# A change to a kernel

A Trainium2 kernel in raw Bass. Each change is traced through the code before it is run; then its result is given, and at the end why.

## The inputs

From the reference program:

~~~python
D_MODEL = 1024
BATCH = 1
SEQ = 256
DEPTH = 2
CHUNK = 64
Q_BLOCK = 128
MEM_LEN = 256
A_HEADS = 8
A_HEAD_DIM = 64
A_LEFT_CHUNKS = 8
A_BAND = (A_LEFT_CHUNKS + 1) * CHUNK
A_REL_MIN = -(CHUNK - 1)
A_REL_MAX = 256
A_REL_SIZE = A_REL_MAX - A_REL_MIN + 1
B_HEADS = 8
B_Q_LORA = 384
B_KV_LORA = 256
B_NOPE = 64
B_ROPE = 32
B_V = 64
ROPE_BASE = 10000.0
C_HEADS = 8
C_HEAD_DIM = 64
N_BRANCHES = 3
BRANCH_WIDTH = 512
A_COLS = 3 * A_HEADS * A_HEAD_DIM
B_COLS = B_Q_LORA + B_KV_LORA + B_ROPE
C_COLS = 3 * C_HEADS * C_HEAD_DIM
GATE_COLS = N_BRANCHES * D_MODEL
IN_COLS = A_COLS + B_COLS + C_COLS + C_HEADS + GATE_COLS
XA_HEADS = 4
XA_HEAD_DIM = 128
FFN_HIDDEN = ((8 * D_MODEL // 3 + 255) // 256) * 256
LN_EPS = 1e-5
RMS_EPS = 1e-6
CTX_LEN = 256
GRID_W = 64
A_WIDTH = 512
A_GROUPS = 4
CHUNK_2 = 128
B_QK_DIM = 64
B_V_DIM = 2 * B_QK_DIM
B_WIDTH = B_HEADS * B_V_DIM
QK_COLS = 2 * B_HEADS * B_QK_DIM
ROPE_THETA = 10000.0
C_WIDTH = 512
CONV_W = 3
N_BRANCH = 3
A_U = 0
def setup_inputs(seed=0):
    out = dict(first_inputs(seed))
    for name, value in second_inputs(seed + 1).items():
        if name != "x":
            out[name + "_2"] = value
    return out
def setup_inputs(seed=0):
    import zlib
    import numpy as np
    out = dict(_drawn_inputs(seed))
    spreads = {}
    factors = {'b_gate': 8.0,
     'b_q_norm': 8.0,
     'b_kv_norm': 8.0,
     'norm1_g_2': 4.497,
     'norm2_g_2': 18.791,
     'sgu_ln_g_2': 49.944,
     'sgu_b_2': 49.648,
     'q_norm_g_2': 29.551,
     'k_norm_g_2': 34.774,
     'lam_q1_2': 3.299,
     'lam_k1_2': 200.0,
     'lam_q2_2': 6.346,
     'lam_k2_2': 200.0,
     'subln_g_2': 200.0,
     'ffn_conv_b_2': 20.447}
    for name, (base, spread) in spreads.items():
        noise = np.random.default_rng([zlib.crc32(name.encode()), seed]).standard_normal(out[name].shape)
        drawn = base * np.exp(spread * noise) if base else spread * noise
        out[name] = __import__('jax').numpy.asarray(drawn.astype(out[name].dtype))
    for name, factor in factors.items():
        out[name] = (out[name] * factor).astype(out[name].dtype)
    return out
~~~

## The kernel

This version passes the check below. Parts that the changes do not touch are left out, as marked.

~~~python
from collections import Counter
from contextlib import ExitStack
import numpy as np
import concourse.bass as bass
from concourse import mybir
F32, F32R, I32, BF16 = mybir.dt.float32, mybir.dt.float32r, mybir.dt.int32, mybir.dt.bfloat16
ALU, ACT, AX = mybir.AluOpType, mybir.ActivationFunctionType, mybir.AxisListType
P, D, T, L = 128, 1024, 256, 2
KD = D // P
CH = 512
SLOTS, UNIT = 4, 1024
FFN = 2816
# ... lines 13 to 19 left out
QL, KVL, NH = 384, 256, 8
QK_COL, V_COL, CIN_COL, GATE2_COL = 1024, 3072, 4096, 5632
SW = 384
HEADS = 3 * NH
P1 = dict(ln_mix_g=0, ln_mix_b=8, ln_xa_g=16, ln_xa_b=24, ln_ffn_g=32, ln_ffn_b=40, b_gate=48, q_norm=72, kv_norm=75, forget=77)
NP1 = 78
P2 = dict(norm1=0, norm2=8, sgu_g=16, q_g=20, k_g=21, sub_g=22, conv=23, ffn_conv=35, ada_b=211)
# ... lines 27 to 34 stand in the diff
TMP, LAT, KR, LSQ, FT = 56, 60, 65, 66, 60
MERGED, MEM = 40, 48
XK, XV, XQ, LNSQ = 0, 4, 8, 16
LATB = 11
HALVES, QUARTERS = (0, 4), (0, 2, 4, 6)
Q2, K2, VL, VC, YB, MG, GB, S2 = 0, 8, 24, 32, 40, 48, 56, 64
# ... lines 41 to 66 left out
def stream(v):
    units = []
# ... lines 69 to 81 left out
    for l in range(L):
# ... lines 83 to 96 left out
        for part in (1, 0):
# ... lines 98 to 109 left out
        first = len(units)
# ... lines 111 to 117 left out
            chunk(ada, c * CH)
        ffn_units(chunk, unit, paired["ffn_w_gu"][l], v["ffn_w_down"][l])
# ... lines 120 to 126 stand in the diff
        branch = (v["w_br_a_2"][l], v["w_br_b_2"][l], v["w_br_c_2"][l])
        def gate(n, d):
            chunk(w_in, GATE2_COL + n * D + d * CH)
# ... lines 130 to 149 left out
class Count:
    def __init__(self):
        self.seen = Counter()
    def next(self, sem, n=1, view=""):
        self.seen[(sem.name, view)] += n
        return self.seen[(sem.name, view)]
    def ahead(self, sem, n=1, view=""):
        return self.seen[(sem.name, view)] + n
    def skip(self, sem, n=1, view=""):
        self.seen[(sem.name, view)] += n
def run(steps):
    for _ in steps:
        pass
# ... lines 163 to 165 left out
def build(nc, a, n_units, n_first, n_dve):
    with ExitStack() as ctx:
# ... lines 168 to 172 left out
        br_hi, br_lo = sb("br_hi", 16 * T, F32R), sb("br_lo", 16 * T, F32R)
# ... lines 174 to 177 left out
        probs = sb("probs", 4 * CH)
        ytok = sb("ytok", 4 * T)
        c1, c2 = sb("c1", NC1), sb("c2", NC2 + 4)
# ... lines 181 to 185 left out
        small = sb("small", 256)
# ... lines 187 to 189 left out
        lin = ctx.enter_context(nc.psum_tensor("lin", [P, 2, 2 * CH], F32))
        aux = ctx.enter_context(nc.psum_tensor("aux", [P, 4, CH], F32))
        def sem(name):
            return ctx.enter_context(nc.semaphore(name))
# ... lines 194 to 199 left out
        inputs_ready = sem("inputs_ready")
# ... lines 201 to 225 left out
        ya_ready, yb_ready, yc_ready = sem("ya_ready"), sem("yb_ready"), sem("yc_ready")
# ... lines 227 to 255 left out
        sgu_in = sem("sgu_in")
        sgu_mm = sem("sgu_mm")
# ... lines 258 to 267 stand in the diff
        mod_trans = sem("mod_trans")
        kv_sent = sem("kv_sent")
# ... lines 270 to 272 left out
        sgu_landed = sem("sgu_landed")
# ... lines 274 to 290 left out
        lin_free = [sem(f"lin_free{i}") for i in range(2)]
        def zt(i, n=1):
            return Z[:, i * T:(i + n) * T]
        def three(ap, n):
            return ap.rearrange("p (n t) -> p n t", n=n)
        def over(ap, n, parts=P):
            return ap.unsqueeze(1).to_broadcast([parts, n, T])
# ... lines 298 to 301 left out
        def wide_aux(h):
            return aux[:, 2 * h:2 * h + 2, :].rearrange("p a b -> p (a b)")
        def stat(step, kind, n=2):
            c = 128 + 16 * (step % 2) + dict(max=0, minus=4, total=8, ratio=12)[kind]
            return small[:, c:c + n]
# ... lines 307 to 314 stand in the diff
            r, j = 64 * m, K2 + 2 * h
# ... lines 316 to 322 stand in the diff
            return Z[:, c:c + P]
        def score(g):
# ... lines 325 to 342 left out
        def _(sp):
            t = Count()
            for dst, src, sem in ((x[:, :], a["x_t"], x_landed), (silc[:, :], a["c_pair"], c_landed), (par2_all[:, :], a["par2"], par_landed),
                                  (par1_all[:, :], a["par1"], par_landed), (c2[:, :], a["const2"], const_landed),
                                  (c1[:, :], a["const1"], const_landed)):
                sp.dma_start(dst, src).then_inc(sem, 16)
# ... lines 349 to 367 left out
        def _(pe):
            t = Count()
            n = [0]
            ident, ones = c1[:, 0:128], c1[:, 128:256]
            def tile(buf, i, n=1):
                return buf[:, i * T:(i + n) * T]
# ... lines 374 to 385 left out
            def feature_units(p, kn=KD, kper=2, base=0, src=None, width=CH, tiles=((0, P), (P, P), (2 * P, P), (3 * P, P)), fresh=(),
                              after=()):
                xh, xl = src or (in_hi, in_lo)
                pe.wait_ge(lin_free[p], t.next(lin_free[p]))
                for k0 in range(0, kn, kper):
                    if k0 in fresh:
                        pe.wait_ge(inputs_ready, t.next(inputs_ready))
# ... lines 393 to 402 left out
            def feature_chunk(*args, **kw):
                run(feature_units(*args, **kw))
            def token_product(out, xh, xl, wh, wl, start, stop):
# ... lines 406 to 415 stand in the diff
                        for tt in range(2):
                            s = slice(k * T + tt * P, k * T + (tt + 1) * P)
                            mm = token_product(lin[:, p, tt * CH:(tt + 1) * CH], xh[:, s], xl[:, s], wh[:, w], wl[:, w],
                                               k == 0, k == KD - 1)
                    mm.then_inc(units_used, 1)
                    if k0 // 2 in after:
                        after[k0 // 2]()
                    yield
            def token_chunk(*args, **kw):
                run(token_units(*args, **kw))
# ... lines 426 to 444 left out
            def mixer_out():
                for k in range(KD - 2):
                    if k in (0, KD // 2):
                        pe.wait_ge(inputs_ready, t.next(inputs_ready))
# ... lines 449 to 500 left out
            def modulation_units(p, middle=None, o=0):
                if o == 0:
                    pe.wait_ge(lin_free[p], t.next(lin_free[p]))
# ... lines 504 to 650 left out
            def first_layer(l):
# ... lines 652 to 674 left out
                pe.wait_ge(inputs_ready, t.next(inputs_ready))
# ... lines 676 to 698 left out
                pe.wait_ge(lin_free[0], t.next(lin_free[0]))
                pe.wait_ge(lin_free[1], t.next(lin_free[1]))
# ... lines 701 to 708 left out
                after = {1: norm_columns}
# ... lines 710 to 714 left out
            def norm_with_modulation():
                first, second = modulation_units(1), modulation_units(1, o=CH)
# ... lines 717 to 732 left out
            def keep_busy(count):
                for _ in range(count):
                    pe.matmul(aux[:, 1, :].rearrange("p (n t) -> p n t", n=8), zero_w[:, 0:1].to_broadcast([P, P]),
                              zero_w[:, :].unsqueeze(1).to_broadcast([P, 8, 64]), start=True, stop=True, skip_group_check=True)
            def rms():
# ... lines 738 to 773 stand in the diff
                    for i in range(2):
                        c = g % 2 * T + i * P
# ... lines 776 to 790 left out
            def diff_values(n, kts):
                h, tt = divmod(n, 2)
                if tt == 0 and t.ahead(yb_taken, 0):
                    pe.wait_ge(yb_taken, t.ahead(yb_taken, 0))
# ... lines 795 to 820 left out
            def second_layer(kts, rotate, start, stored=False):
                def first_scores():
                    pe.wait_ge(qk_done, t.ahead(qk_done, 0))
                    if stored:
                        pe.wait_ge(kv_landed, t.next(kv_landed, 32))
# ... lines 826 to 840 stand in the diff
                    advance(fill, DIFF_BEFORE_T[n])
                    diff_transposes(n, kts)
# ... lines 843 to 860 left out
            def normed_chunk():
                rms()
                feature_chunk(0, fresh=QUARTERS)
            def latent_sums():
# ... lines 865 to 873 stand in the diff
        @block.scalar
        def _(act):
            t = Count()
            n = [0]
            def hi_part():
                i = n[0]
                n[0] += 1
                if i < n_units:
                    s = i % SLOTS
                    act.wait_ge(landed[s], t.next(landed[s], 16))
                    act.wait_ge(units_used, i + 1)
                    act.activation(whi[s][:, :], raw[s][:, :], ACT.Copy).then_inc(hi_ready, 1)
            def hi_parts(count):
                for _ in range(count):
                    hi_part()
            def units_done():
                act.wait_ge(units_used, n[0])
            def units(count):
                for _ in range(count):
                    hi_part()
                    yield
            def evacuate(p, count, dst, src=None, func=ACT.Copy, scale=1.0):
                hi_parts(count)
                units_done()
                act.activation(dst, lin[:, p, :] if src is None else src, func, scale=scale).then_inc(lin_free[p], 1)
            def input_hi(dst, src):
                act.wait_ge(x_ready, t.next(x_ready))
                act.activation(dst, src, ACT.Copy).then_inc(x_hi, 1)
            def root(dst, src, done, scale, e):
                act.activation(dst, src, ACT.Sqrt, bias=eps[0:dst.shape[0], e:e + 1], scale=scale).then_inc(done, 1)
# ... lines 904 to 915 left out
            def latent_square(q):
                act.activation(zt(MG + 2 * q, 2), x[:, quarter(q)], ACT.Square).then_inc(sq_ready, 1)
# ... lines 918 to 922 left out
            def transposed(n):
                act.wait_ge(trans_done, t.next(trans_done))
                act.activation(probs_tr[:, 0:n], aux[:, 2, 0:n], ACT.Copy).then_inc(pt_ready, 1)
            def output_hi(tile, count):
                act.wait_ge(pv_done, t.next(pv_done, count))
                act.activation(br_hi[:, tile * T:(tile + 1) * T], aux[:, 3, 0:T], ACT.Copy).then_inc(y_hi, 1)
            def modulation_units(p, o=0):
# ... lines 930 to 932 left out
                act.activation(ytok[0:4, o:o + CH], lin[0:4, p, o:o + CH], ACT.Copy).then_inc(mod_row, 1)
                yield
            def gate_units(p, br, d):
# ... lines 936 to 941 left out
                i.then_inc(lin_free[p], 1)
# ... lines 943 to 1012 left out
            def first_layer(l):
# ... lines 1014 to 1048 left out
                last = l == L - 1
# ... lines 1050 to 1082 left out
            def norm_with_modulation(split=True):
                act.preload_act_table(ACT.Sqrt)
                first, second = modulation_units(1), modulation_units(1, CH)
# ... lines 1086 to 1097 left out
            def ffn(conv, context_norm=False):
                def hidden(j, units):
# ... lines 1100 to 1110 left out
                    act.activation(br_hi[:, b * CH:(b + 1) * CH], zt(base + 12 + 2 * p, 2), ACT.Copy).then_inc(hid_hi, 1)
# ... lines 1112 to 1122 left out
            def rms(x, fresh=False, then=None):
                act.preload_act_table(ACT.Sqrt)
                for q in range(4):
                    if fresh:
                        if q == 2:
                            hi_part()
                        act.wait_ge(resid2, t.next(resid2))
                    act.activation(zt(MG + 2 * q, 2), x[:, quarter(q)], ACT.Square).then_inc(sq_ready, 1)
                norm_root(0, 1)
                if then:
# ... lines 1133 to 1158 stand in the diff
                    s = aux[:, m, 0:kts * P]
                    act.activation(s, s, ACT.Exp, bias=stat(n, "minus")[:, m:m + 1], scale=query_scale(n)[:, m:m + 1], accum_out=stat(n, "total")[:, m:m + 1])
                act.drain().then_inc(exp_done, 1)
            def gates_out(p, dst):
                units_done()
                act.activation(dst, lin[:, p, :], ACT.Sigmoid).then_inc(lin_free[p], 1)
                act.drain().then_inc(gate_ready, 1)
            def second_fill():
# ... lines 1167 to 1172 left out
                for i in range(4):
# ... lines 1174 to 1179 left out
                    gates_out(1, zt(S2 + 4 * (i % 2), 4))
                    yield
                    yield from units(2)
# ... lines 1183 to 1189 stand in the diff
                    act.dma_start(zt(VC, 8), a["kv_store"][:, 8 * T:16 * T]).then_inc(kv_landed, 16)
                if normed is not None:
                    rms(x, normed, ACT.Gelu_apprx_tanh)
                evacuate(0, 4, zt(GB, 4), func=ACT.Gelu_apprx_tanh)
                evacuate(1, 4, zt(GB + 4, 4), func=ACT.Gelu_apprx_tanh)
                act.drain().then_inc(gelu_ready, 1)
# ... lines 1196 to 1208 stand in the diff
                diff_exps(0, kts)
                evacuate(1, 1, zt(v + 4, 4))
# ... lines 1211 to 1223 left out
                act.activation(small[:, 176:192], small[:, 160:176], ACT.Sqrt, scale=2.0 ** -16).then_inc(yb_std, 1)
                hi_parts(3)
                gates_out(1, zt(GB, 4))
                for h in range(2):
                    act.wait_ge(yb_trans, t.next(yb_trans))
                    act.activation(br_hi[:, (4 + 4 * h) * T:(8 + 4 * h) * T], wide_aux(h), ACT.Copy,
                                   scale=small[:, 20:21]).then_inc(yb_hi, 1)
# ... lines 1231 to 1240 left out
            for p in range(2):
                act.sem_inc(lin_free[p], 1)
# ... lines 1243 to 1246 left out
            act.activation(c4[:, :, 0:2], c2v, ACT.Copy).then_inc(silu_hi, 1)
            act.dma_start(ytok[:, 0:T].bitcast(I32), a["positions"].to_broadcast([P, T])).then_inc(pos_landed, 16)
# ... lines 1249 to 1252 left out
            act.activation(rope_t[64:128, :], probs[64:128, 0:T], ACT.Sin).then_inc(rope_sin, 1)
            for l in range(L):
                first_layer(l)
# ... lines 1256 to 1270 stand in the diff
                hi_part()
                quarter_hi(q, scaled(q))
            evacuate(1, 1, zt(VL + 4, 4))
            quarter_hi(3, scaled(3))
            act.drain().then_inc(kv_copied, 1)
            act.wait_ge(qk_done, 6)
            act.dma_start(a["kv_store"][:, 0:8 * T].rearrange("p (n t) -> p n t", n=8),
                          zt(K2, 16).rearrange("p (n s t) -> p n s t", n=8, s=2)[:, :, 0]).then_inc(kv_sent, 16)
            act.wait_ge(kv_copied, 1)
            act.dma_start(a["kv_store"][:, 8 * T:16 * T], zt(VL, 8)).then_inc(kv_sent, 16)
# ... lines 1281 to 1283 left out
        def _(dve):
# ... lines 1285 to 1287 left out
            def copy(dst, src):
                return dve.tensor_scalar(dst, src, 1.0, None, ALU.mult)
            def tt_(dst, a0, b0, op):
                return dve.tensor_tensor(dst, a0, b0, op)
            def lo_part():
                i = n[0]
                n[0] += 1
                if i < n_dve:
                    s = i % SLOTS
                    dve.wait_ge(hi_ready, i + 1)
                    tt_(wlo[s][:, :], raw[s][:, :], whi[s][:, :].bitcast(F32), ALU.subtract).then_inc(lo_dve, 1)
            def units(count):
                for _ in range(count):
                    lo_part()
                    yield
            def lo_parts(count):
                run(units(count))
            def units_done():
                dve.wait_ge(units_used, n[0])
# ... lines 1307 to 1312 left out
            def par2(name, l, k=0, count=1):
                c = l * NP2 + P2[name] + k
                return par2_all[:, c:c + count]
            def input_lo(dst, src, hi):
                dve.wait_ge(x_hi, t.next(x_hi))
                tt_(dst, src, hi.bitcast(F32), ALU.subtract).then_inc(inputs_ready, 1)
# ... lines 1319 to 1336 left out
            def residual(src, free=None):
                for h in range(2):
                    for q in quarters_done(2 * h):
                        i = dve.scalar_tensor_tensor(x[:, quarter(q)], x[:, quarter(q)], ALPHA, src(q), ALU.mult, ALU.add)
                        if free and q % 2:
                            i.then_inc(free[h], 1)
                        settle().then_inc(resid_ready, 1)
            def centre():
                dve.wait_ge(mean_ready, t.next(mean_ready))
                for q in range(4):
                    tt_(three(x[:, quarter(q)], 2), three(x[:, quarter(q)], 2), over(mean_out, 2), ALU.subtract).then_inc(centred, 1)
            def inverse_std():
                dve.wait_ge(std_ready, t.next(std_ready))
                dve.reciprocal(token_inverse, token_std).then_inc(inverse_ready, 1)
# ... lines 1351 to 1396 left out
            def latent_norm(l):
                dve.wait_ge(std_ready, t.next(std_ready))
                inv = lin[:, 0, CH:CH + 2 * T]
# ... lines 1400 to 1489 left out
            def first_layer(l):
# ... lines 1491 to 1540 left out
                last = l == L - 1
# ... lines 1542 to 1551 left out
            def norm_with_modulation(l, name, chunks, split=True):
# ... lines 1553 to 1558 left out
                for i, c in enumerate(chunks):
                    rows = l * 96 + c * 8
                    last = tt_(mods_all[:, rows:rows + 8].rearrange("p (t s) -> p t s", s=2),
# ... lines 1562 to 1610 left out
            def ffn(l, conv, context_norm=False):
                def hidden(j, count):
                    p, b = j % 2, j % 3
                    if conv:
# ... lines 1615 to 1625 left out
                        for c in range(4):
                            last = dve.scalar_tensor_tensor(o[c][:, 0:T - 1], u[c][:, 1:T], w[c][:, 2:3], o[c][:, 0:T - 1],
                                                            ALU.mult, ALU.add)
                        last.then_inc(lin_free[p], 1)
# ... lines 1630 to 1637 left out
                    tt_(h, zt(base + 8 + 2 * p, 2), value, ALU.mult).then_inc(hid_f32, 1)
                    if conv:
                        settle()
                    else:
                        settle().then_inc(lin_free[p], 1)
# ... lines 1643 to 1655 left out
                if context_norm:
                    for q in range(4):
                        quarter_lo(q, ctx_scaled[:, quarter(q)])
            def layer_params(l, stream):
                copy(mod[:, :], mods_all[:, :].rearrange("p (t s) -> p t s", s=2)[:, l * 48:(l + 1) * 48, stream])
                dve.tensor_scalar(qk_gain[:, 0:1], par2("q_g", l), 64 ** -0.5, None, ALU.mult)
                copy(qk_gain[:, 1:2], par2("k_g", l))
                settle()
                for i, (sc, g) in enumerate(((8, "norm1"), (32, "norm2"))):
                    dve.scalar_tensor_tensor(mscale[:, 8 * i:8 * i + 8], mod[:, sc:sc + 8], 1.0, par2(g, l, 0, 8), ALU.add, ALU.mult)
                settle()
            def psum_lo(h, p):
# ... lines 1668 to 1682 left out
            def gated_residual(x, gate):
                for h in range(2):
                    for q in quarters_done(2 * h):
                        for k in (2 * q, 2 * q + 1):
                            xs = x[:, k * T:(k + 1) * T]
# ... lines 1688 to 1722 stand in the diff
                    if tap == 0:
                        i = dve.tensor_scalar(o, u, w, None, ALU.mult)
                    elif tap == 1:
# ... lines 1726 to 1728 left out
                if tap == 2:
                    i.then_inc(lin_free[1], 1)
                settle()
            def second_fill(l):
# ... lines 1733 to 1749 left out
                for i in range(4):
# ... lines 1751 to 1753 left out
                    if i == 0:
                        dve.wait_ge(x_hi, t.next(x_hi))
                        s = slice(12 * T, 16 * T)
                        tt_(br_lo[:, s], lin[:, 0, :], br_hi[:, s].bitcast(F32), ALU.subtract).then_inc(lin_free[0], 1)
# ... lines 1758 to 1765 left out
                    if i < 2:
                        tt_(out, lin[:, 0, :], gate, ALU.mult).then_inc(lin_free[0], 1)
                    else:
                        tt_(lin[:, 0, :], lin[:, 0, :], gate, ALU.mult)
                        settle()
                        tt_(out, lin[:, 0, :], out, ALU.add).then_inc(lin_free[0], 1)
                    settle()
                    yield
            def diff_heads(l, kts):
# ... lines 1775 to 1781 left out
                def combine(n):
# ... lines 1783 to 1790 left out
                    dve.scalar_tensor_tensor(p, aux[:, 1, 0:kts * P], ratio[:, 1:2], p, ALU.mult, ALU.add).then_inc(probs_ready, 1)
# ... lines 1792 to 1812 left out
            def second_layer(l, x, kts, rotate):
                dve.wait_ge(sgu_landed, t.next(sgu_landed, 48))
                lam0, lam1 = c2[:, NC2 + 2 * l:NC2 + 2 * l + 1], c2[:, NC2 + 2 * l + 1:NC2 + 2 * l + 2]
                lam = zt(S2 + 4)
                tt_(probs[:, 0:P], lam[:, 0:P], lam[:, P:2 * P], ALU.mult)
# ... lines 1818 to 1823 stand in the diff
                    dve.bn_stats(small[:, 28 + 6 * tt:34 + 6 * tt], zt(GB + 4 + 2 * tt, 2))
                settle()
# ... lines 1826 to 1831 left out
                for tt in range(2):
                    vt = zt(GB + 4 + 2 * tt, 2)
                    last = dve.tensor_scalar(vt, vt, small[:, 40 + 2 * tt:41 + 2 * tt], small[:, 14 + tt:15 + tt],
                                             ALU.subtract, ALU.mult)
                last.then_inc(sgu_in, 1)
# ... lines 1837 to 1844 left out
                def gating_lo():
                    dve.wait_ge(x_hi, t.next(x_hi))
# ... lines 1847 to 1854 stand in the diff
                tt_(small[:, 22:23], small[:, 19:20], small[:, 18:19], ALU.subtract)
                settle()
# ... lines 1857 to 1865 left out
                dve.tensor_scalar(var, var, 2.0 ** 10 / P, RMS_EPS, ALU.mult, ALU.add).then_inc(yb_sum, 1)
# ... lines 1867 to 1883 left out
                for d in range(2):
# ... lines 1885 to 1892 left out
                    settle().then_inc(lin_free[p], 1)
# ... lines 1894 to 1908 left out
            tt_(c4[:, :, 2:4], c2v, c4[:, :, 0:2].bitcast(F32), ALU.subtract).then_inc(silu_lo, 1)
# ... lines 1910 to 1913 left out
            ang, turns, r = probs[rows, T:2 * T], probs[rows, 2 * T:3 * T], probs[rows, 0:T]
# ... lines 1915 to 1933 left out
            dve.tensor_scalar(r, r, column["turn"], 3.1415925, ALU.add, ALU.min)
# ... lines 1935 to 1942 left out
            second_layer(0, context, 2, False)
            layer_params(1, 1)
# ... lines 1945 to 1951 stand in the diff
            dve.wait_ge(kv_copied, 1)
# ... lines 1953 to 1956 left out
            settle().then_inc(out_ready, 1)
# ... lines 1958 to 1964 stand in the diff
    q, k = np.arange(T).reshape(2, P, 1), np.arange(T).reshape(1, 1, T)
# ... lines 1966 to 1972 left out
    c1[64:128, C1["quarter"]] = np.repeat([0.25, 0.0], 2 * half)
    c1[64:128, C1["turn"]] = np.repeat([0.25 * 6.283185307179586, 0.0], 2 * half)
# ... lines 1975 to 1988 stand in the diff
    return c1, c2
# ... lines 1990 to 1994 left out
def kernel(**inputs):
# ... lines 1996 to 2000 left out
    c1, c2 = shape_constants()
    one = [tiles(v[n]) for n in ("ln_mix_g", "ln_mix_b", "ln_xa_g", "ln_xa_b", "ln_ffn_g", "ln_ffn_b")]
    gate = tiles(v["b_gate"]).reshape(L, 3, P, 2, 4).transpose(0, 2, 3, 1, 4).reshape(L, P, 24)
    forget = np.pad(v["b_forget"], ((0, 0), (0, P - NH)))[:, :, None]
    par1 = np.concatenate(one + [gate, tiles(v["b_q_norm"]), tiles(v["b_kv_norm"]), forget], -1)
# ... lines 2006 to 2012 stand in the diff
    data = dict(
        x_t=feature_major(v["x"]), ctx_t=feature_major(v["ctx_2"]), mem_t=feature_major(v["mem"]),
        positions=v["positions"], const1=c1, const2=c2, wstream=weights,
        par1=par1.transpose(1, 0, 2).reshape(P, L * NP1), par2=par2.transpose(1, 0, 2).reshape(P, L * NP2),
# ... lines 2017 to 2023 stand in the diff
            for n, w in data.items()}
    args["out"] = nc.dram_tensor("out_x", (P, KD * T), F32, kind="ExternalOutput").ap()
    args["kv_store"] = nc.dram_tensor("kv_store", (P, 16 * T), F32, kind="Internal").ap()
# ... lines 2027 to 2030 left out
~~~

## The check

Each version is built for the chip and then run in the instruction-level simulator with its race detector on. The run must end, and the outputs must be finite and agree with the reference within bounds. A version can fail by a data race, a semaphore race, a deadlock, NaN or inf, wrong values, a read of memory that it has not written, or a refusal by the build. The simulator fills memory that was never written with NaN and refuses most reads of bytes that still belong to an earlier tile. The race detector takes semaphore waits and drains, with what follows from them, as order. Queue order serves between TensorE's matmuls and transposes, except in the row-tile case below; on another engine it does not order a compute instruction's write after an earlier compute instruction's read, whatever the distance. It also counts as data races, when nothing orders them, two engines on one PSUM bank and 32-partition quadrant, reads included; two matmuls from different row tiles of one tiling mode into one bank and quadrant; and two Pool instructions in which different Q7 cores both read or both write the same 16 partitions, the cores being counted from each operand's start partition. A wait on an engine's compute instruction covers its earlier compute instructions. Most reads of SBUF or PSUM bytes last written under another tensor's name are refused, padding included.

## Change 1, to the kernel above

~~~diff
--- before.py
+++ after.py
@@ -27,8 +27,9 @@
 NP2 = 259
 C1 = dict(ident=0, ones=128, chunk=256, causal=640, invf=1024, sign=1025, quarter=1026, turn=1027, pick=1028)
 NC1 = 1030
-C2 = dict(blk=0, perm=128, cos=256, sin=512)
+C2 = dict(cos=0, sin=128, turn=256)
 NC2 = 768
+ROTATED = np.arange(64).reshape(2, 2, 16).transpose(1, 0, 2).reshape(64)
 AQ, AK, AV, REL = 0, 4, 8, 12
 GATES = 0
 BQ, BK, BV, CQ, CK, CV = 24, 32, 40, 44, 48, 52
@@ -120,7 +121,7 @@
         for c in ADA_LN_FFN:
             chunk(ada, c * CH)
     def by_heads(w):
-        qk = w[:, QK_COL:V_COL].reshape(D, 2, 2, NH, 64).swapaxes(2, 3).reshape(D, V_COL - QK_COL)
+        qk = w[:, QK_COL:V_COL].reshape(D, 2, 2, NH, 64).swapaxes(2, 3)[..., ROTATED].reshape(D, V_COL - QK_COL)
         return np.concatenate([w[:, :QK_COL], qk, w[:, V_COL:]], -1)
     def second(l):
         w_in = by_heads(v["w_in_2"][l])
@@ -258,10 +259,8 @@
         qk_sq = sem("qk_sq")
         qk_ss = sem("qk_ss")
         qk_std = sem("qk_std")
-        qk_raw = sem("qk_raw")
-        qk_swap = sem("qk_swap")
-        qk_inverse = sem("qk_inverse")
-        qk_wide = sem("qk_wide")
+        qk_turned = sem("qk_turned")
+        qk_trans = sem("qk_trans")
         qk_done = sem("qk_done")
         v_stored = sem("v_stored")
         mod_row = sem("mod_row")
@@ -307,8 +306,14 @@
         qk_root = qk_inv[:, 48:64]
         def qk_scale(c):
             return qk_inv[:, 16 * min(c, 2):16 * min(c, 2) + 16]
+        def qk_turn(c):
+            return zt(YB + 4 * (c % 2), 4)
+        def qk_table(c, sine, tt):
+            o = C2["turn"] + 256 * (c // 2) + 128 * sine + 64 * tt
+            return c2[:, o:o + 64]
         context = zt(VL, 8)
         qk_gain = small[:, 24:26]
+        qk_squares = small[:, 64:80]
         def key_tiles(c, side):
             return zt(K2 + 8 * c, 8).rearrange("p (n s t) -> p n s t", n=4, s=2)[:, :, side]
         def head_keys(m, h, kts):
@@ -316,7 +321,7 @@
             return zt(j, 2)[r:r + 64] if kts == 4 else zt(j + 1)[r:r + 64]
         def query_scale(n):
             h, tt = divmod(n, 2)
-            c = 16 * (h // 4) + 4 * (h % 4) + 2 * tt
+            c = 16 * (h // 4) + 8 * tt + 2 * (h % 4)
             return qk_inv[:, c:c + 2]
         def head_values(h, kt, kts):
             c = (VL if kt < 2 and kts == 4 else VC) * T + h // 4 * 2 * CH + kt % 2 * CH + h % 4 * P
@@ -406,10 +411,12 @@
                 pe.matmul(out, xh, wh, start=start, stop=False, skip_group_check=True)
                 pe.matmul(out, xh, wl, start=False, stop=False, skip_group_check=True)
                 return pe.matmul(out, xl, wh, start=False, stop=stop, skip_group_check=True)
-            def token_units(p, src=None, after=()):
+            def token_units(p, src=None, after=(), fresh=()):
                 xh, xl = src or (in_hi, in_lo)
                 pe.wait_ge(lin_free[p], t.next(lin_free[p]))
                 for k0 in range(0, KD, 2):
+                    if k0 in fresh:
+                        pe.wait_ge(inputs_ready, t.next(inputs_ready))
                     wh, wl = next_unit()
                     for k in range(k0, k0 + 2):
                         w = slice((k - k0) * CH, (k - k0 + 1) * CH)
@@ -738,36 +745,18 @@
                 token_sums(MG, 0)
                 spread_inverse(0)
                 keep_busy(10)
-            def qk_partners(rotate):
-                if rotate:
-                    pe.wait_ge(qk_raw, t.next(qk_raw))
-                    if t.ahead(qk_done, 0):
-                        pe.wait_ge(qk_done, t.ahead(qk_done, 0))
-                    for h in range(2):
-                        mm = pe.matmul(aux[:, 2 + h, :], c2[:, C2["perm"]:C2["perm"] + P], zt(YB + 2 * h, 2), start=True, stop=True)
-                    mm.then_inc(qk_swap, 1)
-            def qk_sums(rotate, free=None):
-                qk_partners(rotate)
+            def qk_transposes(c, free=None):
+                pe.wait_ge(qk_turned, t.next(qk_turned))
                 if free:
                     pe.wait_ge(free, t.ahead(free))
-                pe.wait_ge(qk_sq, t.next(qk_sq))
                 if t.ahead(qk_done, 0):
                     pe.wait_ge(qk_done, t.ahead(qk_done, 0))
-                for j in range(4):
+                for h in range(4):
                     for tt in range(2):
-                        mm = pe.matmul(aux[:, 0, 4 * j + 2 * tt:4 * j + 2 * tt + 2], probs[:, j * T + tt * P:j * T + (tt + 1) * P],
-                                       c2[:, C2["blk"]:C2["blk"] + P:P // 2], start=True, stop=True)
-                mm.then_inc(qk_ss, 1)
+                        mm = pe.transpose(wide_aux(1 - c % 2)[:, h * T + tt * P:h * T + (tt + 1) * P],
+                                          qk_turn(c)[:, tt * CH + h * P:tt * CH + (h + 1) * P], ident)
+                mm.then_inc(qk_trans, 1)
                 t.skip(qk_done)
-            def qk_spread(c):
-                pe.wait_ge(qk_inverse, t.next(qk_inverse))
-                for j in range(4):
-                    for tt in range(2):
-                        for m in range(2):
-                            r = qk_scale(c)[:, 4 * j + 2 * tt + m:4 * j + 2 * tt + m + 1]
-                            mm = pe.matmul(aux[64 * m:64 * m + 64, j // 2, j % 2 * T + tt * P:j % 2 * T + (tt + 1) * P],
-                                           r.to_broadcast([P, 64]), ident, start=True, stop=True)
-                mm.then_inc(qk_wide, 1)
             def spatial_mix():
                 pe.wait_ge(sgu_in, t.next(sgu_in))
                 for g in range(4):
@@ -826,15 +815,9 @@
                     diff_scores(0, kts)
                 start()
                 token_chunk(1)
-                feature_chunk(0, after={2: spatial_mix})
+                token_chunk(0, after={2: spatial_mix})
                 for c in range(4):
-                    after = {0: lambda: qk_sums(rotate, ya_ready if c == 0 else None)}
-                    if c > 1:
-                        after[1] = lambda: qk_spread(c)
-                    if c < 3:
-                        feature_chunk((c + 1) % 2, after=after)
-                    else:
-                        token_chunk(0, after=after)
+                    token_chunk((c + 1) % 2, after={2: lambda: qk_transposes(c, ya_ready if c == 1 else None)})
                 token_chunk(1, after={1: first_scores})
                 fill = second_fill()
                 for n in range(STEPS):
@@ -865,9 +848,10 @@
                 pe.wait_ge(qk_done, t.ahead(qk_done, 0))
                 token_sums(MG, 0)
             second_layer(2, False, lambda: feature_chunk(0, fresh=QUARTERS, after={1: norm_columns}))
-            normed_chunk()
-            feature_chunk(1, after={0: lambda: qk_sums(False), 1: lambda: qk_spread(2)})
-            token_chunk(0, after={0: lambda: qk_sums(False), 1: lambda: qk_spread(3), 3: latent_sums})
+            rms()
+            token_chunk(0, fresh=QUARTERS)
+            token_chunk(1, after={2: lambda: qk_transposes(2)})
+            token_chunk(0, after={2: lambda: qk_transposes(3), 3: latent_sums})
             token_chunk(1, after={0: lambda: spread_inverse(0)})
             for l in range(L):
                 second_layer(4, True, normed_chunk if l else lambda: feature_chunk(0, fresh=QUARTERS), l == 1)
@@ -1133,26 +1117,25 @@
                     act.preload_act_table(then)
                 for q in range(4):
                     quarter_hi(q, scaled(q))
-            def qk_chunk(p, c, rotate, first=None, last=None):
-                yield from units(1)
-                if first:
-                    first()
-                yield from units(3)
-                units_done()
+            def qk_chunk(p, roots, last=None, end=None):
+                hi_part()
+                roots()
+                hi_parts(2)
                 if last:
                     last()
-                if rotate:
-                    gain = qk_gain[:, c // 2:c // 2 + 1]
-                    act.activation(zt(YB, 4), lin[:, p, :], ACT.Copy, scale=gain).then_inc(qk_raw, 1)
+                hi_part()
+                units_done()
+                if end:
+                    end()
                 act.activation(probs[:, 0:2 * CH], lin[:, p, :], ACT.Square).then_inc(qk_sq, 1)
             def qk_roots():
                 act.wait_ge(qk_ss, t.next(qk_ss))
-                root(qk_root, aux[:, 0, 0:16], qk_std, 1.0 / 64, 1)
-            def values_chunk(p, dst, first=None):
-                hi_parts(1)
-                if first:
-                    first()
-                evacuate(p, 3, dst)
+                root(qk_root, qk_squares, qk_std, 1.0 / 64, 1)
+            def qk_out(c, rotate, side=None):
+                act.wait_ge(qk_trans, t.next(qk_trans))
+                dst = three(zt(Q2 + 4 * c, 4), 4) if c < 2 else key_tiles(c - 2, (0 if rotate else 1) if side is None else side)
+                act.activation(dst, three(wide_aux(1 - c % 2), 4), ACT.Copy,
+                               scale=1.0 if rotate else qk_gain[:, c // 2:c // 2 + 1]).then_inc(qk_done, 1)
             def diff_exps(n, kts):
                 act.wait_ge(maxed, t.next(maxed))
                 for m in range(2):
@@ -1183,7 +1166,7 @@
             def second_layer(l, x, kts, rotate, normed=None):
                 act.dma_start(zt(S2, 2), a["sgu_w"][l * P:(l + 1) * P, :]).then_inc(sgu_landed, 16)
                 act.dma_start(zt(S2 + 2, 2), a["sgu_b"][l:l + 1, :].to_broadcast([P, CH])).then_inc(sgu_landed, 16)
-                act.dma_start(zt(S2 + 4), a["lam"][l:l + 1, :].to_broadcast([P, T])).then_inc(sgu_landed, 16)
+                act.dma_start(zt(S2 + 4, 2), a["lam"][l:l + 1, :].to_broadcast([P, CH])).then_inc(sgu_landed, 16)
                 if rotate and l == 1:
                     act.dma_start(zt(K2, 16).rearrange("p (n s t) -> p n s t", n=8, s=2)[:, :, 1],
                                   a["kv_store"][:, 0:8 * T].rearrange("p (n t) -> p n t", n=8)).then_inc(kv_landed, 16)
@@ -1196,13 +1179,17 @@
                 def value_std():
                     act.wait_ge(v_stats, t.next(v_stats))
                     root(small[:, 12:14], small[:, 41:44:2], v_std, 1.0, 1)
-                run(qk_chunk(0, 0, rotate, value_std, lambda: input_hi(br_hi[:, 0:4 * T], wide_aux(0))))
+                qk_chunk(0, value_std, None, lambda: input_hi(br_hi[:, 0:4 * T], wide_aux(0)))
+                v = VL if rotate else VC
                 for c in range(1, 4):
-                    run(qk_chunk(c % 2, c, rotate, qk_roots))
-                v = VL if rotate else VC
-                if rotate and l == 0:
-                    act.wait_ge(kv_sent, t.next(kv_sent, 32))
-                values_chunk(0, zt(v, 4), qk_roots)
+                    if c == 3 and rotate and l == 0:
+                        act.wait_ge(kv_sent, t.next(kv_sent, 32))
+                    qk_chunk(c % 2, qk_roots, lambda: qk_out(c - 1, rotate))
+                hi_part()
+                qk_roots()
+                hi_parts(2)
+                qk_out(3, rotate)
+                evacuate(0, 1, zt(v, 4))
                 act.wait_ge(lam_sum, t.next(lam_sum))
                 act.activation(small[:, 18:20], small[:, 16:18], ACT.Exp).then_inc(lam_exp, 1)
                 hi_parts(3)
@@ -1256,15 +1243,18 @@
             act.preload_act_table(ACT.Gelu_apprx_tanh)
             second_layer(0, context, 2, False)
             rms(context, True)
-            run(qk_chunk(0, 2, False))
-            run(qk_chunk(1, 3, False, qk_roots))
+            qk_chunk(0, lambda: None)
+            latent_square(0)
+            qk_chunk(1, qk_roots, lambda: qk_out(2, False, 0))
             hi_part()
+            latent_square(1)
             qk_roots()
-            for q in range(3):
-                latent_square(q)
-                hi_part()
+            hi_part()
+            latent_square(2)
+            hi_part()
+            qk_out(3, False, 0)
             latent_square(3)
-            evacuate(0, 0, zt(VL, 4))
+            evacuate(0, 1, zt(VL, 4))
             norm_root(0, 1)
             act.preload_act_table(ACT.Gelu_apprx_tanh)
             for q in range(3):
@@ -1688,35 +1678,51 @@
                             dve.scalar_tensor_tensor(xs, aux[:, k // 2, (k % 2) * T:(k % 2 + 1) * T], mod[:, gate + k:gate + k + 1], xs,
                                                      ALU.mult, ALU.add)
                         settle().then_inc(resid2, 1)
-            def qk_chunk(c, rotate, between=None, side=None):
-                p, z = c % 2, three(lin[:, c % 2, :], 4)
-                gain = qk_gain[:, c // 2:c // 2 + 1]
-                cos, sin = c2[:, C2["cos"]:C2["cos"] + T], c2[:, C2["sin"]:C2["sin"] + T]
-                dst = three(zt(Q2 + 4 * c, 4), 4) if c < 2 else key_tiles(c - 2, (0 if rotate else 1) if side is None else side)
-                turned = three(probs[:, 2 * CH:4 * CH], 4)
+            def maps(ap, tt):
+                return ap[:, tt * CH:(tt + 1) * CH].rearrange("p (n d) -> p n d", d=64)
+            def part(ap, tt, s):
+                return ap[:, tt * CH:(tt + 1) * CH].rearrange("p (n s d) -> p n s d", s=2, d=32)[:, :, s]
+            def over_maps(ap, n):
+                return ap.unsqueeze(1).to_broadcast([P, 8, n])
+            def qk_tables(l):
+                gains = zt(S2 + 5)
+                for i in range(2):
+                    for sine in range(2):
+                        for tt in range(2):
+                            o = C2["sin" if sine else "cos"] + 64 * tt
+                            dve.scalar_tensor_tensor(qk_table(2 * i, sine, tt), c2[:, o:o + 64], (64 ** -0.5, 1.0)[i],
+                                                     gains[:, 128 * i + 64 * sine:128 * i + 64 * sine + 64], ALU.mult, ALU.mult)
+                settle()
+            def qk_chunk(c, rotate, between=None):
+                p = c % 2
+                z, y, b = lin[:, p, :], qk_turn(c), probs[:, 2 * CH:4 * CH]
+                scale = qk_scale(c).unsqueeze(2).to_broadcast([P, 16, 64])
                 if between:
                     between()
                 dve.wait_ge(qk_sq, t.next(qk_sq))
+                dve.tensor_reduce(qk_squares, probs[:, 0:2 * CH].rearrange("p (n d) -> p n d", d=64), AX.X, ALU.add).then_inc(qk_ss, 1)
+                if t.next(qk_done) > 2:
+                    dve.wait_ge(qk_done, t.ahead(qk_done, -2))
                 if rotate:
-                    dve.scalar_tensor_tensor(z, z, gain, over(cos, 4), ALU.mult, ALU.mult)
+                    for tt in range(2):
+                        tt_(maps(y, tt), maps(z, tt), over_maps(qk_table(c, 0, tt), 64), ALU.mult)
+                    for tt in range(2):
+                        for s in range(2):
+                            i = tt_(part(b, tt, s), part(z, tt, 1 - s), over_maps(qk_table(c, 1, tt)[:, 32 * s:32 * s + 32], 32), ALU.mult)
+                    i.then_inc(lin_free[p], 1)
                     settle()
-                if rotate:
-                    dve.wait_ge(qk_swap, t.next(qk_swap))
-                    tt_(turned, three(wide_aux(1), 4), over(sin, 4), ALU.mult)
+                    tt_(y, y, b, ALU.add)
                     settle()
                 dve.wait_ge(qk_std, t.next(qk_std))
-                i = dve.reciprocal(qk_scale(c), qk_root)
-                if c > 1:
-                    i.then_inc(qk_inverse, 1)
-                if rotate:
-                    tt_(dst, z, turned, ALU.add).then_inc(lin_free[p], 1)
-                else:
-                    dve.tensor_scalar(dst, z, gain, None, ALU.mult).then_inc(lin_free[p], 1)
-                settle()
-                if c > 1:
-                    dve.wait_ge(qk_wide, t.next(qk_wide))
-                    tt_(dst, dst, three(wide_aux(0), 4), ALU.mult)
-                settle().then_inc(qk_done, 1)
+                dve.reciprocal(qk_scale(c), qk_root)
+                settle()
+                if rotate and c > 1:
+                    tt_(y.rearrange("p (n d) -> p n d", d=64), y.rearrange("p (n d) -> p n d", d=64), scale, ALU.mult)
+                elif c > 1:
+                    tt_(y.rearrange("p (n d) -> p n d", d=64), z.rearrange("p (n d) -> p n d", d=64), scale, ALU.mult).then_inc(lin_free[p], 1)
+                elif not rotate:
+                    copy(y, z).then_inc(lin_free[p], 1)
+                settle().then_inc(qk_turned, 1)
             def conv_taps(l, tap):
                 for k in range(4):
                     o, u, w = zt(S2 + 4 + k), lin_tile(1, k), par2("conv", l, 4 * (1, 0, 2)[tap] + k)
@@ -1818,6 +1824,8 @@
                 tt_(small[:, 20:21], par2("sub_g", l), lam1, ALU.mult)
                 settle()
                 dve.tensor_reduce(small[:, 16:18], three(probs[:, 0:P], 2), AX.X, ALU.add).then_inc(lam_sum, 1)
+                if rotate:
+                    qk_tables(l)
                 lo_parts(8)
                 dve.wait_ge(gelu_ready, t.next(gelu_ready))
                 for tt in range(2):
@@ -1847,8 +1855,6 @@
                     tt_(br_lo[:, 0:4 * T], wide_aux(0), br_hi[:, 0:4 * T].bitcast(F32), ALU.subtract).then_inc(ya_ready, 1)
                 for c in range(4):
                     lo_parts(4)
-                    if c == 2 and rotate and l == 0:
-                        dve.wait_ge(kv_sent, t.next(kv_sent, 32))
                     qk_chunk(c, rotate, gating_lo if c == 0 else None)
                 lo_parts(8)
                 dve.wait_ge(lam_exp, t.next(lam_exp))
@@ -1945,7 +1951,7 @@
             rms_modulate(context, 0, 0)
             for k in (2, 3):
                 lo_parts(4)
-                qk_chunk(k, False, side=0)
+                qk_chunk(k, False)
             layer_params(0, 0)
             rms_modulate(x, 0, 0)
             lo_parts(8)
@@ -1958,7 +1964,6 @@
 def tiles(v):
     return v.reshape(v.shape[:-1] + (-1, P)).swapaxes(-1, -2)
 def shape_constants():
-    i = np.arange(P)
     c1 = np.zeros((P, NC1), np.float32)
     c1[:, 0:P] = np.eye(P)
     c1[:, P:2 * P] = 1.0 / D
@@ -1975,14 +1980,12 @@
     for r in range(4):
         c1[r, C1["pick"] + r % 2] = 1.0
     c2 = np.zeros((P, NC2 + 4), np.float32)
-    c2[:, 0:P] = (i[:, None] // 64 == i[None] // 64)
-    c2[i ^ 16, P + i] = 1.0
-    tok = np.arange(T)
+    tok = np.arange(T).reshape(2, P).T[:, :, None]
     inv = np.float32(10000.0) ** (-np.arange(16, dtype=np.float32) / 16)
-    pos = np.where(((i % 64) // 32 == 0)[:, None], (tok // 64)[None], (tok % 64)[None]).astype(np.float32)
-    ang = pos * inv[i % 16][:, None]
-    c2[:, C2["cos"]:C2["cos"] + T] = np.cos(ang)
-    c2[:, C2["sin"]:C2["sin"] + T] = np.sin(ang) * np.where(i % 32 < 16, -1.0, 1.0)[:, None]
+    pos = np.where(ROTATED // 32 == 0, tok // 64, tok % 64).astype(np.float32)
+    ang = (pos * inv[ROTATED % 16]).reshape(P, 2 * 64)
+    c2[:, C2["cos"]:C2["cos"] + P] = np.cos(ang)
+    c2[:, C2["sin"]:C2["sin"] + P] = np.sin(ang) * np.tile(np.repeat([-1.0, 1.0], 32), 2)
     for l in range(L):
         lam = 0.8 - 0.6 * np.exp(-0.3 * l)
         c2[:, NC2 + 2 * l], c2[:, NC2 + 2 * l + 1] = lam, 1.0 - lam
@@ -2006,7 +2009,8 @@
     conv = tiles(v["conv_w_2"]).transpose(0, 2, 1, 3).reshape(L, P, 12)
     taps = np.concatenate([v["ffn_conv_w_2"], v["ffn_conv_b_2"][:, None]], 1)
     taps = taps.reshape(L, 4, 2, NCH, 2, P).transpose(0, 5, 3, 2, 4, 1).reshape(L, P, 16 * NCH)
-    twice = [np.concatenate([v[n], v[n]], -1)[:, :, None] for n in ("q_norm_g_2", "k_norm_g_2")]
+    gains = [v[n][:, ROTATED] for n in ("q_norm_g_2", "k_norm_g_2")]
+    twice = [np.concatenate([g, g], -1)[:, :, None] for g in gains]
     par2 = np.concatenate([tiles(v["norm1_g_2"]), tiles(v["norm2_g_2"]), tiles(v["sgu_ln_g_2"])] + twice
                           + [tiles(v["subln_g_2"]), conv, taps, tiles(v["ada_b_2"])], -1)
     weights, n_first = stream(v)
@@ -2017,7 +2021,8 @@
         c_pair=np.stack([tiles(v["c_2"][0]), tiles(v["c_ctx_2"])], -1).reshape(P, 2 * KD),
         rel=relative_tiles(v["a_rel_bias"]),
         sgu_w=v["sgu_w_2"].transpose(0, 3, 1, 2).reshape(L * P, CH), sgu_b=v["sgu_b_2"].reshape(L, CH),
-        lam=np.concatenate([v[n] for n in ("lam_q1_2", "lam_q2_2", "lam_k1_2", "lam_k2_2")], -1),
+        lam=np.concatenate([v[n] for n in ("lam_q1_2", "lam_q2_2", "lam_k1_2", "lam_k2_2")]
+                           + [w for g in gains for w in (g, np.roll(g, 32, -1))], -1),
     )
     nc = bacc.Bacc("TRN2", target_bir_lowering=False, num_devices=1)
     args = {n: nc.dram_tensor(f"in_{n}", w.shape, mybir.dt.from_np(w.dtype), kind="ExternalInput").ap()
~~~

### Trace

1. Hunks in order.
   - C2 layout and ROTATED: c2 columns 0:128 cos, 128:256 sin, 256:768 derived tables.
   - `by_heads`: permutes the 64 columns of each q/k map.
   - Semaphores: `qk_raw`, `qk_swap`, `qk_inverse`, `qk_wide` go; `qk_turned`, `qk_trans` come.
   - Helpers: `qk_turn` (Z tiles 40..47), `qk_table`, `qk_squares` (small 64:80), `query_scale` index.
   - PE: `token_units` gains `fresh`; `qk_transposes` replaces the partner, sum and spread matmuls. It writes aux banks 2,3 for even c and 0,1 for odd c.
   - PE order in `second_layer` and in the context tail: q/k chunks become token-major.
   - ACT: `qk_chunk`, `qk_roots`, new `qk_out` (reads `wide_aux` and `qk_gain`, writes Q2/K2, increments `qk_done`); the lam DMA doubles in width; ACT's `kv_sent` wait moves ahead of the c=3 call.
   - DVE: `qk_tables`, a new `qk_chunk`, loss of the `kv_sent` wait, context tail calls without `side`.
   - Host: cos/sin tables, permuted gains, lam row of 512.

2. Is the rotation still the same function? ROTATED maps position s*32+half*16+j to original half*32+s*16+j. The old partner `i ^ 16` flips s, so it is now the other 32-half, which `part(z, tt, 1 - s)` reads. The sign was -1 for `i % 32 < 16`, that is s=0; `np.repeat([-1.0, 1.0], 32)` agrees. The sine term needs the partner's gain, and `np.roll(g, 32, -1)` gives it. `tok` is (128,2,1), so `ang` reshapes to (128,128). Values agree.

3. Do the table bytes exist? The lam row is 4*64 + 4*64 = 512 columns, landing in `zt(S2 + 4, 2)`. `gains = zt(S2 + 5)` is its second half, with q g, q rolled, k g, k rolled at 128*i+64*sine. DVE waits `sgu_landed` by 48 first. Outputs run from column 256 to 767, below NC2=768, and `settle()` follows. This closes.

4. Do the scales line up? `tensor_reduce` gives 16 sums in order tt*8 + map. Head h, token tile tt lies at 8*tt + 2*(h%4), which is the new `query_scale`. For keys, the [P,16,64] broadcast uses the same order. Whether another user shares small 64:80 lies in lines left out.

5. Can a transpose buffer be overwritten early? In the k-th chunk overall `t.next(qk_done)` is k, and from k=3 DVE waits for k-2. The sequence is 0,1,2,3 then 2,3 then 0..3 twice, so parity alternates and k-2 is the earlier user of the same four Z tiles. `qk_out` for k-2 waits on `qk_trans`, so the PE has read them. This closes.

6. Are the aux banks free? c=0 uses banks 2,3. c=1 uses banks 0,1, which held the spatial mix; `free` is `ya_ready` there, incremented by DVE's `tt_(br_lo[:, 0:4 * T], wide_aux(0), ...)`. DVE had waited for the ACT read through `x_hi`. Later chunks wait for all previous `qk_done`. The lambda runs inside its own loop trip, so c is current. Closed for the printed users.

7. Does the chain of waits cycle? For chunk c, ACT supplies one `hi_part`, the previous root, two more hi parts, then waits for the previous transpose. PE runs that transpose after its third unit (`after={2: ...}`), so three hi parts are enough. The root needs `qk_ss` from chunk c-1, which DVE sends once `qk_sq` has arrived. For c=0 the `end` call feeds `x_hi` before the Square, matching DVE's `between` before its `qk_sq` wait. No cycle appears.

8. Are probs, `qk_squares` and `qk_root` reused in order? Square of chunk c+1 follows ACT's wait on `qk_ss` of chunk c, after the reduction. The next reduction follows `qk_sq`, incremented by ACT after its root. The next root follows `qk_ss` of c+1, and DVE settled after its reciprocal of c. Closed.

9. K2 and the stored keys: for l=0 with rotation, ACT waits for `kv_sent` by 32 before the c=3 call, and `qk_out(2)` is inside that call. The store waits `qk_done` 6, which is 4+2. Closed.

10. New read: `qk_gain` on ACT. Without rotation `qk_out` executes
    `scale=1.0 if rotate else qk_gain[:, c // 2:c // 2 + 1]`.
    For c=2 and 3 that is small column 25. Who writes column 25 next, and does anything hold it back? In the context tail DVE runs `layer_params(1, 1)`, `rms_modulate`, `qk_chunk(2, False)`, `qk_chunk(3, False)`, then directly `layer_params(0, 0)`. The latter does `copy(mod[:, :], ...)`, then writes `qk_gain[:, 0:1]`, then `copy(qk_gain[:, 1:2], par2("k_g", l))`. It has no wait, and `copy` is only a `tensor_scalar`.

11. Counts for this tail. The context layer used `qk_done` 1..4, so these chunks are 5 and 6. In the last DVE chunk t.next gives 6, and the only `qk_done` wait is for 4. Its last instruction is `settle().then_inc(qk_turned, 1)`. PE cannot begin chunk 6's transposes before that increment, and ACT's `qk_out(3, False, 0)` waits for `qk_trans`, after those transposes. The ACT read of column 25 therefore comes after `qk_turned`, as does the DVE write, and nothing orders the two. Could `qk_out(2, False, 0)` also be late? DVE waits `qk_std` for chunk 6, whose root ACT issues after `qk_out(2)`, so that one is ordered. Only chunk 6 is exposed.

12. Does a later wait rescue it? `rms_modulate(x, 0, 0)` comes after the write, so its waits are too late. The old code read the gain on DVE itself, with `settle()` after it, so moving the read to ACT opened the gap. DVE has two small writes ahead, while ACT still needs eight PE transposes. The write will normally land first, giving layer 1's context keys layer 0's gain as well as being unordered.

13. Other places where `layer_params` follows an ACT gain read: `layer_params(1, 1)` comes after the whole context layer, whose first scores wait on all four `qk_done` and feed DVE's `diff_heads`. Ordered. The rotated layers use scale 1.0 and do not read it.

14. Build legality: the DVE operations take one PSUM tensor (`z`) and an SBUF second input, within the Trainium skill's PSUM rule of one PSUM tensor input per VectorE instruction. Transposes put 128 fp32 columns inside one bank. Nothing is refused here.

15. Weighing: arithmetic, tables, buffers and wait counts hold where printed. The fault is the unordered ACT read of `qk_gain[:, 1:2]` in `qk_out(3, False, 0)` against the DVE copy in `layer_params(0, 0)`. It exists on every schedule, because no wait joins the two. The wrong gain is its consequence, and would be seen later than the race detector's report. The forecast is a data race.

Verdict before the run: it fails with a data race (chance of passing: 4 in 100).

### Result

The version failed with a data race.

~~~text
RaceCondition: Single-core race (core 0)
READ(small) without proper synchronization with prior op WRITE(small) which is DVE instruction #1163, but this READ is only synchronized with DVE instructions through #1160.
Prior Instruction I-31607 : DVE TensorScalarPtr out=[dt.float32@small_set+25:[[256, 128], [1, 1]]] in=[dt.float32@par2_all_set+21:[[518, 128], [1, 1]], 1] op0=AluOpType.mult reverse0=False op1=AluOpType.bypass reverse1=False apply_transpose=False is_tensor_scalar_addr=False is_scalar_tensor_tensor=False is_tensor_tensor_scan=False negate_second_output=False 
Current Instruction I-28138 : ACT Activation wait:S[qk_trans]>=6 out=[dt.float32@Z_set+4096:[[18432, 128], [512, 4], [1, 256]]] in=[dt.float32@aux_set:[[2048, 128], [1, 1024]], 0, dt.float32@small_set+25:[[256, 128], [1, 1]], 0] func=ActivationFunctionType.Copy  update:S[qk_done]++1
~~~

## Trying a fix

Steps 10 to 12 found it. DVE #1163 (I-31607) is the write of `small` column 25; the ACT read (I-28138, `qk_trans` at 6) is `qk_out(3, False, 0)`, ordered only after #1160. The DVE needs `qk_done` at 6 before `layer_params(0, 0)`.

~~~diff
--- before.py
+++ after.py
@@ -1953,4 +1953,5 @@
                 lo_parts(4)
                 qk_chunk(k, False)
+            dve.wait_ge(qk_done, 6)
             layer_params(0, 0)
             rms_modulate(x, 0, 0)
~~~

The sixth `qk_done` is the increment of the exposed ACT read, so the gain is rewritten only afterwards. The new risk is a deadlock if PE still needs low parts for the three units before its transposes. ACT's `norm_root`, on which `rms_modulate` likely waits, already follows that whole chunk ahead of `lo_parts(8)`, so a cycle is unlikely. Left-out users of `small[:, 64:80]` and the rotated layers, perhaps not yet run, weigh more. Chance of passing: 77 in 100.

The patched version passed the check.

The run confirms the named pair as the fault and shows no deadlock and no second fault; the patched version was not run on a chip. The forecast's `rms_modulate` wait was a guess at left-out lines. The patch cures the fault: the gain copy now follows the ACT read. It gives up the overlap of that read with all of `layer_params(0, 0)`, including the `mod` copy. Only the write of column 25 needs the wait. A wait for that count inside `layer_params` would have to be kept out of the earlier calls, since `layer_params(1, 1)` runs before the fifth and sixth `qk_done`.

## Why change 1 failed

The deciding rule comes from the check's text: the race detector takes semaphore waits and drains, with what follows from them, as order. An increment orders what waits for it, not what its own engine does next. Before the change the DVE itself read the gain in these unrotated chunks and called `settle()` before its next rewrite, so there reader and writer were one engine.

A chip is exposed too: the Trainium skill's architecture overview calls unsynchronised access by independent engines a real hazard, and here layer 0's gain could scale layer 1's context keys. No chip run shows it.

The trace in hindsight. Steps 10 and 11 decided it, and both hold. The message bears out step 12's expectation that the write comes before the read in the simulator. Step 11's clearing of `qk_out(2, False, 0)` also recounts correctly. Step 4 left the other users of small 64:80 to unseen lines; the patched version keeps `qk_squares` there and passes, so in the simulator that doubt is closed.

To carry over. When a change moves the read of a parameter column from the engine that writes it to another engine, find the next rewrite of that column and check that a wait, or a chain of waits, puts that rewrite after the moved read, above all at the last chunk of a phase.
